# A change to a kernel

A Trainium2 kernel in raw Bass. Each change is traced through the code before it is run; then its result is given, and at the end why.

## The inputs

From the reference program:

~~~python
D_MODEL = 2048
BATCH = 1
SEQ = 256
DEPTH = 1
DEC_BATCH = 8
DEC_SEQ = 1
PAST_LEN = 2048
PAGE_SIZE = 128
S5_WIDTH = D_MODEL // 2
S5_GROUP = 16
S5_GROUPS = S5_WIDTH // S5_GROUP
S5_STATE = 64
HG_WIDTH = D_MODEL // 2
HG_HEAD_DIM = 128
HG_HEADS = HG_WIDTH // HG_HEAD_DIM
HG_CHUNK = 64
SPLIT_SIZES = (S5_WIDTH, HG_WIDTH, HG_WIDTH, HG_WIDTH, HG_WIDTH, D_MODEL, D_MODEL)
IN_COLS = sum(SPLIT_SIZES)
SPLIT_POINTS = tuple(np.cumsum(SPLIT_SIZES)[:-1].tolist())
N_GROUPS = 4
EXPERTS_PER_GROUP = 8
N_EXPERTS = N_GROUPS * EXPERTS_PER_GROUP
TOP_K = 2
D_EXPERT = 256
PLE_DIM = 256
DEEPNORM_ALPHA = (2 * DEPTH) ** 0.25
DEEPNORM_BETA = (8 * DEPTH) ** -0.25
LN_EPS = 1e-5
RMS_EPS = 1e-6
DT_MIN = 1e-3
DT_MAX = 1e-1
kernel_name = "s5_hgrn2_gated_parallel_hiermoe_decoder_step"
F32 = jnp.float32
~~~

The reference program's inputs, by name, type and shape:

~~~text
x_prompt: float32 [1, 256, 2048]
x_sample: float32 [8, 1, 2048]
p_prompt: float32 [1, 1, 256, 256]
p_sample: float32 [1, 8, 1, 256]
state_s5_re: float32 [1, 8, 64, 64]
state_s5_im: float32 [1, 8, 64, 64]
state_hgrn: float32 [1, 8, 8, 128, 128]
w_in: float32 [1, 2048, 9216]
s5_lambda_re: float32 [1, 64, 64]
s5_lambda_im: float32 [1, 64, 64]
s5_log_dt: float32 [1, 64]
s5_b_re: float32 [1, 64, 64, 16]
s5_b_im: float32 [1, 64, 64, 16]
s5_c_re: float32 [1, 64, 16, 64]
s5_c_im: float32 [1, 64, 16, 64]
s5_d: float32 [1, 1024]
s5_w_glu: float32 [1, 1024, 1024]
hg_lower_bounds: float32 [1, 1024]
hg_norm_gain: float32 [1, 128]
w_branch_a: float32 [1, 1024, 2048]
w_branch_b: float32 [1, 1024, 2048]
w_out: float32 [1, 2048, 2048]
ln1_gain: float32 [1, 2048]
ln1_bias: float32 [1, 2048]
w_group_router: float32 [1, 2048, 4]
b_group_router: float32 [1, 4]
w_expert_router: float32 [1, 2048, 32]
b_expert_router: float32 [1, 32]
w_exp_gate: float32 [1, 32, 2048, 256]
w_exp_up: float32 [1, 32, 2048, 256]
w_exp_down: float32 [1, 32, 256, 2048]
w_ple_proj: float32 [1, 256, 2048]
w_ple_gate: float32 [1, 2048, 2048]
ln2_gain: float32 [1, 2048]
ln2_bias: float32 [1, 2048]
~~~

## The kernel

This version passes the check below. Parts that the changes do not touch are left out, as marked.

~~~python
from contextlib import ExitStack
import numpy as np
import concourse.bass as bass
from concourse import mybir
F32 = mybir.dt.float32
F32R = mybir.dt.float32r
I32 = mybir.dt.int32
U32 = mybir.dt.uint32
ALU = mybir.AluOpType
ACT = mybir.ActivationFunctionType
AX_X = mybir.AxisListType.X
P = 128
D = 2048
KD = D // P
T = 256
NB = 8
NT = T + NB
# ... lines 18 to 21 left out
HEADS, HEAD = 8, 128
HG = 4
# ... lines 24 to 29 stand in the diff
PAIRS = [[2 * g, 2 * g + 1] for g in range(NEXP // 2)]
QUADS = [[WIDE + 4 * g + i for i in range(4)] for g in range((NEXP - WIDE) // 4)]
PLANS = [[[0, 1, 2, 3], [4, 5, 6, 7]] + QUADS[:2] + PAIRS[4:6] + QUADS[2:]] + [PAIRS] * 4
BLOCKS = [[[0, 1], [2, 3], [4, 5], [6, 7], [8]]] + [[[2 * b, 2 * b + 1] for b in range(len(PAIRS) // 2)]] * 4
# ... lines 34 to 39 left out
TOK = [(0, 128), (128, 128), (256, 8)]
NORM_ORDER = (2, 0, 1)
# ... lines 42 to 48 stand in the diff
    c[:, C_ID:C_ID + 128] = np.eye(128)
    c[:, C_LT:C_LT + 128] = r[:, None] < r[None, :]
    c[:, C_IO:C_IO + 128] = r[None, :]
    c[:, C_MJ:C_MJ + 4] = (r[:, None] // 32) == np.arange(4)
    c[:, C_MC:C_MC + 2] = ((r[:, None] // 16) % 2) == np.arange(2)
# ... lines 54 to 59 stand in the diff
            (s // (2 * w) == t // (2 * w)) & (s // w % 2 == 0) & (t // w % 2 == 1))
    return c
RD = 4
RH = 2
BLK_IN, BLK_GLU, BLK_BB, BLK_BA, BLK_O, BLK_END = 0, 18, 20, 24, 28, 32
N_IN, N_GLU, N_BB, N_BA, N_O, N_END = 0, 72, 76, 84, 92, 108
# ... lines 66 to 70 left out
def build(nc, t, outs):
# ... lines 72 to 74 left out
    R_XT = R_CONST + 17920
    R_Z = R_XT + KD * NT * 4
    ZSZ = KW * NT * 4
    R_GAB = R_Z + 5 * ZSZ
    R_RAW = R_GAB + 2 * KD * NT * 4
    R_HI = R_RAW + RD * 8192
    R_AR = R_HI + RH * 8192
    assert R_AR + 59776 <= end
    used_const = [R_CONST]
    def at(name, off, shape, dt=F32):
        return nc.alloc_sbuf_tensor_at(name, shape, dt, offset=off)
# ... lines 86 to 93 left out
    ident = const("ident", [P, 128])
# ... lines 95 to 102 left out
    masks = const("masks", [P, 8, 128])
# ... lines 104 to 118 left out
    stats = const("stats", [P, 3, 4, 6])
    mv = const("mv", [P, 3, 2])
    rstd = const("rstd", [P, 3])
    nmr = const("nmr", [P, 3])
    XT = at("XT", R_XT, [P, KD, NT])
    U = at("U", R_Z, [P, KW, NT])
    Q = at("Q", R_Z + ZSZ, [P, KW, NT])
    FG = at("FG", R_Z + 2 * ZSZ, [P, KW, NT])
    IV = at("IV", R_Z + 3 * ZSZ, [P, KW, NT])
    G = at("G", R_Z + 4 * ZSZ, [P, KW, NT])
# ... lines 129 to 138 left out
    BBT = at("BBT", R_AR + 32768, [P, 2, KW, 128])
    CT = at("CT", R_AR + 40960, [P, 2, KW, 128])
# ... lines 141 to 189 left out
    MH = at("MH", R_Z + ZSZ, [P, KD, NT], F32R)
    ML = at("ML", R_Z + 3 * ZSZ, [P, KD, NT], F32R)
# ... lines 192 to 198 left out
    atok = at("atok", R_Z, [P, 3, D])
# ... lines 200 to 205 left out
    SelT = at("SelT", R_AR + 47104, [P, 2, NT], F32R)
    outh = at("outh", R_AR + 16384, [P, 2, 512], F32R)
# ... lines 208 to 214 stand in the diff
    combg = at("combg", masks_at + 3072, [P, 2])
    ln2 = at("ln2", R_Z + 24576, [P, 2, D])
    ln2row = at("ln2row", finT_at, [16, 256])
    rowhi = at("rowhi", xs_at, [16, 256], F32R)
    rowlo = at("rowlo", xs_at + 1024, [16, 256], F32R)
# ... lines 220 to 225 stand in the diff
    wall = at("wall", R_AR + 47264, [P, 2, 36])
    diag = at("diag", sigtmp_at, [P, 2, NT])
# ... lines 228 to 272 left out
    with ExitStack() as ctx:
        def sem(name):
            return ctx.enter_context(nc.semaphore(name))
        bank = [ctx.enter_context(nc.psum_tensor(f"bank{n}", [P, 512], F32)) for n in range(8)]
        s_const, s_id, s_vec = sem("const_loaded"), sem("identity_loaded"), sem("vectors_loaded")
        s_mask = sem("level_masks_loaded")
        s_x = [sem("x_quarter0_loaded"), sem("x_quarter1_loaded"), sem("x_right_loaded")]
        s_par, s_bc = sem("s5_params_loaded"), sem("s5_bc_loaded")
# ... lines 281 to 287 stand in the diff
        sig_ready = sem("sigmoid_ready")
        misc_ready = sem("side_bank_ready")
# ... lines 290 to 310 left out
        h_fin, h_done = sem("hg_final"), sem("hg_done")
# ... lines 312 to 317 stand in the diff
        logT_done, logT_read = sem("logits_summed"), sem("logits_copied")
# ... lines 319 to 327 left out
        m_used = sem("expert_chunk_used")
        silu_done, hid_done, hidT_done = sem("silu_done"), sem("hidden_done"), sem("hidden_transposed")
        out_high, out_low = sem("expert_out_high"), sem("expert_out_low")
        f_var, f_sq, f_out = sem("final_variance"), sem("final_deviation"), sem("final_ready")
        y_out = sem("y_stored")
# ... lines 333 to 375 left out
        misc = {}
# ... lines 377 to 383 left out
        def next_block(rnd, g):
            blk, half, last = block_of(rnd, g)
            return blk + 1 if last and blk + 1 < len(BLOCKS[rnd]) else None
        m_at, m_size = {}, []
# ... lines 388 to 401 left out
        for rnd, plan in enumerate(PLANS):
            for g, experts in enumerate(plan):
                for s in range(4):
                    for i in range(len(experts)):
                        m_at["g", rnd, g, s, i] = len(m_size)
                        m_size.append(32)
                    if rnd == 0 and g in PLE_AT:
                        ple_places(PLE_AT[g], PLE_SLICE.get(s, ()))
# ... lines 410 to 417 stand in the diff
            h = [i for i, (n0, n1) in enumerate(pieces(rnd, g)) if n0 <= nb < n1][0]
            eng.wait_ge(m_used, m_at["d", rnd, g, h, len(PLANS[rnd][g]) - 1] + 1)
# ... lines 420 to 425 left out
        def side_read(eng, name):
            n, b, use = misc[name]
            eng.wait_ge(misc_read[b], use)
        def summed(eng, blk, m):
            if m < 3:
                eng.wait_ge(acc_ready, 3 * blk + m + 1)
                return
            for b0, n0, kqs in ((BLK_O, N_O, 4), (BLK_BA, N_BA, 2), (BLK_BB, N_BB, 2),
                                (BLK_GLU, N_GLU, 2), (BLK_IN, N_IN, 4)):
                if blk >= b0:
                    eng.wait_ge(chunk_used, n0 + kqs * (blk - b0 + 1))
# ... lines 437 to 439 left out
        def _(pe):
            ring = [4, 5, 6, 7]
            def side(name):
                b = ring[0]
                ring.append(ring.pop(0))
                uses[b] += 1
                misc[name] = (len(misc), b, uses[b])
                if uses[b] > 1:
                    pe.wait_ge(misc_read[b], uses[b] - 1)
                return bank[b]
            def stored(name):
                side_read(pe, name)
            def mm(out, w, x, start, stop):
                return nc.tensor.matmul(out, w, x, start=start, stop=stop)
# ... lines 454 to 517 left out
            def hgrn(hg, p):
# ... lines 519 to 538 left out
                if p in range(8):
# ... lines 540 to 543 left out
                    for hp in range(2):
# ... lines 545 to 547 left out
                        for q in range(4):
                            hh, c = 2 * hp + q // 2, q % 2
                            cs = slice(c * 128, (c + 1) * 128)
# ... lines 551 to 692 left out
            def dense(n0, n1, blk0, kqs, xh, xl, after=None, parts=(0, 0)):
                for n in range(n0, n1):
                    kq, blk = (n - n0) % kqs, blk0 + (n - n0) // kqs
# ... lines 696 to 744 left out
            def logits_by_token():
                b = side("log")
                pe.wait_ge(logT_read, 1)
                for tt, (t0, tn) in enumerate(TOK):
                    last = nc.tensor.transpose(b[0:tn, tt * 36:(tt + 1) * 36], logT[:, t0:t0 + tn],
                                               ident[0:36, 0:36])
# ... lines 751 to 757 stand in the diff
                for tt, (t0, tn) in enumerate(TOK):
                    cs = slice(tt * FIXED, (tt + 1) * FIXED)
                    for s in range(tt):
                        mm(b[0:tn, cs], ones[:, 0:tn], memn[:, s, 0:FIXED], s == 0, False)
                    mm(b[0:tn, cs], lowtri[0:tn, 0:tn], memn[0:tn, tt, 0:FIXED], tt == 0, True)
                for tt, (t0, tn) in enumerate(TOK):
                    last = mm(b[:, 3 * FIXED:3 * FIXED + NEXP], ones[0:tn, :], memn[0:tn, tt], tt == 0, tt == 2)
                last.then_inc(misc_ready, 1)
            def counts():
                b = side("rank")
                pe.wait_ge(oh_ready, 3)
                for tt, (t0, tn) in enumerate(TOK):
                    cs = slice(tt * NEXP, (tt + 1) * NEXP)
# ... lines 771 to 778 left out
            def banks_free(m):
                if downs[0]:
                    pe.wait_ge(out_low, 4 * downs[0] - 3 + m)
# ... lines 782 to 785 left out
            def ple_gate(cb, kq):
                c = m_at["pg", cb, kq]
                m_landed(pe, c)
                if cb == 0 and kq == 0:
                    pe.wait_ge(ht_done, KD)
                for m in range(4):
# ... lines 792 to 798 stand in the diff
                last.then_inc(m_used, 1)
            def ple_projection(cb):
                c = m_at["pp", cb]
                m_landed(pe, c)
# ... lines 803 to 809 stand in the diff
                last.then_inc(m_used, 1)
                ples[0] += 1
            def ple_tokens(cb):
                pe.wait_ge(ple_mul, 4 * cb + 4)
                for tt, (t0, tn) in enumerate(TOK):
# ... lines 815 to 832 left out
            def slots(rnd, g):
                ne = len(PLANS[rnd][g])
                blk, half, _ = block_of(rnd, g)
# ... lines 836 to 870 left out
            def scatter(rnd, g, nb):
                if nb == 0:
                    stored(("st", rnd, g))
                pe.wait_ge(out_low, 4 * (first_group[rnd] + g) + nb + 1)
                for tt, (t0, tn) in enumerate(TOK):
# ... lines 876 to 881 stand in the diff
                blk, place_in_block, _ = block_of(rnd, g)
                if place_in_block == 0 and (rnd, g) != (0, 0):
                    for u in range(5, 8):
                        stored(("ga", rnd, blk, u))
# ... lines 886 to 889 left out
                for s in range(4):
                    slot = [m_at["g", rnd, g, s, i] for i in range(ne)]
                    if (rnd, g) == (0, 0):
# ... lines 893 to 895 left out
                        stored(("ga", 0, 0, 2 * s + 1))
                    for i in range(ne):
                        m_landed(pe, slot[i])
                    for k in range(4):
                        kx = 4 * s + k
# ... lines 901 to 907 stand in the diff
                                last.then_inc(m_used, 1)
                    between(s)
            def down(rnd, g, after=None):
                ne = len(PLANS[rnd][g])
                width = 128 // ne
                stored(("hid", rnd, g))
                for h, (n0, n1) in enumerate(pieces(rnd, g)):
                    if after is not None and h:
                        for nb in range(*pieces(rnd, g)[h - 1]):
                            after(nb)
                    slot = [m_at["d", rnd, g, h, i] for i in range(ne)]
                    for i in range(ne):
                        m_landed(pe, slot[i])
                    for nb in range(n0, n1):
                        banks_free(nb)
                        for j in range(2):
                            for i in range(ne):
# ... lines 925 to 931 stand in the diff
                    for nb in range(*pieces(rnd, g)[-1]):
                        after(nb)
                downs[0] += 1
# ... lines 935 to 941 left out
            def expert_round(rnd):
                groups = len(PLANS[rnd])
# ... lines 944 to 948 left out
                for g in range(groups):
# ... lines 950 to 973 left out
                    if g:
                        down(rnd, g - 1)
                    if rnd == 0 and g in PLE_AT:
                        ple_tokens(PLE_AT[g])
# ... lines 978 to 984 stand in the diff
                    b = side(("row", again, r))
                    for q in range(2):
                        one = pick[:, 2 * r + q:2 * r + q + 1].to_broadcast([16, 128])
# ... lines 988 to 1000 stand in the diff
            def small_inputs():
                with nc.allow_non_contiguous_dma(reason="three short vectors, a feature on each partition"):
                    sp.dma_start(dskip[:, :], t["s5_d"][0].rearrange("(k p) -> p k", p=P)).then_inc(s_vec, 16)
                    sp.dma_start(lbraw[:, :], t["hg_lower_bounds"][0].rearrange("(k p) -> p k", p=P)).then_inc(
                        s_vec, 16)
                    sp.dma_start(gnorm[:, :], t["hg_norm_gain"][0].rearrange("(k p) -> p k", p=P)).then_inc(s_vec, 16)
                for i, n in enumerate(("s5_b_re", "s5_b_im")):
                    sp.dma_start(braw[:, i], t[n][0].rearrange("(t g) n c -> (g n) t c", g=2)).then_inc(s_bc, 16)
                for i, n in enumerate(("s5_c_re", "s5_c_im")):
                    sp.dma_start(craw[:, i], t[n][0].rearrange("(k g) c n -> (g c) k n", g=8)).then_inc(s_bc, 16)
                for i, n in enumerate(("state_s5_re", "state_s5_im")):
                    sp.dma_start(snat[:, i], t[n][0].rearrange("(r b) (t g) n -> (b t) r (g n)", r=2, g=2)).then_inc(
                        s_bc, 16)
                sp.dma_start(lowtri[:, :], cc[:, C_LT:C_LT + 128]).then_inc(s_const, 16)
                sp.dma_start(iota[:, :], cc[:, C_IO:C_IO + 128]).then_inc(s_const, 16)
                sp.dma_start(small[:, :], cc[:, C_MJ:C_MJ + 16]).then_inc(s_const, 16)
            sp.dma_start(ident[:, :], cc[:, C_ID:C_ID + 128]).then_inc(s_id, 16)
            for i, cs in enumerate((slice(0, D // 4), slice(D // 4, D // 2), slice(D // 2, D))):
                sp.dma_start(xtok[:, 0:2, cs], t["x_prompt"][0][:, cs].rearrange("(t p) d -> p t d", p=P)).then_inc(
                    s_x[i], 32)
                sp.dma_start(xtok[0:NB, 2, cs], t["x_sample"].rearrange("b a d -> (b a) d")[:, cs]).then_inc(
                    s_x[i], 16)
            sp.dma_start(dtn[:, :], t["s5_log_dt"][0].rearrange("(t g) -> t g", g=2)).then_inc(s_par, 16)
            for i, n in enumerate(("s5_lambda_re", "s5_lambda_im")):
                sp.dma_start(parnat[:, i, :], t[n][0].rearrange("(t g) n -> t (g n)", g=2)).then_inc(s_par, 16)
            for n in range(N_END):
                if n == 3:
                    small_inputs()
                if n >= RD:
                    sp.wait_ge(chunk_used, n - RD + 1)
                c = chunk(n)
# ... lines 1032 to 1039 stand in the diff
                    sp.wait_ge(chunk_used, N_END - RD + c - 4 + 1)
                else:
                    sp.wait_ge(chunk_used, N_END - RH + c - 8 + 1)
            def ple_load(cb, kqs):
# ... lines 1044 to 1058 stand in the diff
                def expert(g, i):
                    e = plan[g][i]
                    return bass.ds(e if e < FIXED else number[g][i], 1)
                def gate_up_load(g, s):
                    for i in range(len(plan[g])):
                        c = m_at["g", rnd, g, s, i]
# ... lines 1065 to 1082 stand in the diff
                        number[g] = [sp.value_load(order[0:1, e:e + 1], min_val=0, max_val=NEXP - 1)
                                     for e in plan[g]]
# ... lines 1085 to 1088 left out
                    if g:
                        down_load(g - 1)
# ... lines 1091 to 1102 stand in the diff
            with sp.If(more > 0):
                sp.wait_ge(y_out, 80)
# ... lines 1105 to 1107 left out
                sp.wait_ge(y_out, 160)
            sp.wait_ge(y_out, 80)
        @block.gpsimd
        def _(pool):
            def state_view(x, h):
                return x[0, :, h].rearrange("b k v -> k b v")
            for k in range(KD):
                side_read(pool, ("x", k))
                nc.gpsimd.tensor_tensor(XL[:, k, :], XT[:, k, :], XH[:, k, :].bitcast(F32),
                                        ALU.subtract).then_inc(xt_done, 1)
            pool.wait_ge(trig_done, 3)
            for n, w in enumerate(LEVELS[:-1]):
                cr = Pr[:, :, w - 1:w].to_broadcast([P, NST, w])
                ci = Pi[:, :, w - 1:w].to_broadcast([P, NST, w])
                for i, (dst, x, y, op) in enumerate(((Pr, cr, ci, ALU.subtract), (Pi, ci, cr, ALU.add))):
                    tmp = ptmp[:, :, 0:w]
                    new = dst[:, :, w:2 * w]
                    nc.gpsimd.tensor_tensor(tmp, Pr[:, :, 0:w], x, ALU.mult).then_inc(tab_part, 1)
                    nc.gpsimd.tensor_tensor(new, Pi[:, :, 0:w], y, ALU.mult).then_inc(tab_part, 1)
                    pool.wait_ge(tab_part, 4 * n + 2 * i + 2)
                    nc.gpsimd.tensor_tensor(new, tmp, new, op).then_inc(tab_done, 2)
# ... lines 1129 to 1135 stand in the diff
                               finT[:, ri, :]).then_inc(st_out, 16)
            pool.wait_ge(outT, 2)
            for ri in range(2):
                pool.dma_start(outs[5 + ri][0].rearrange("(r b) (t g) n -> (b t) r (g n)", r=2, g=2),
# ... lines 1140 to 1145 left out
            for h in range(HEADS):
                hg, hh = divmod(h, HG)
                pool.wait_ge(h_new, h + 1)
                pool.dma_start(state_view(outs[7], h), stS[:, h % 2]).then_inc(h_sto[h % 2], 16)
                if h + 2 < HEADS:
                    pool.wait_ge(misc_ready, misc[("os", hg, hh)][0] + 1)
# ... lines 1152 to 1157 left out
            pool.wait_ge(chunk_used, N_BB)
            pool.dma_start(ptok[:, 0:2, :], t["p_prompt"][0, 0].rearrange("(t p) c -> p t c", p=P)).then_inc(
                p_ld, 16)
            pool.dma_start(ptok[0:NB, 2, :], t["p_sample"][0].rearrange("b a c -> (b a) c")).then_inc(p_ld, 32)
            pool.wait_ge(chunk_used, N_BA)
# ... lines 1163 to 1173 left out
            for i, n in enumerate(("ln2_gain", "ln2_bias")):
                pool.dma_start(ln2row[8 * i:8 * i + 8, :], t[n][0].rearrange("(r n) -> r n", r=8)).then_inc(ln2_ld, 16)
            pool.wait_ge(chunk_used, N_END)
            nc.gpsimd.memset(hS[:, :, :].bitcast(F32), 0.0).then_inc(zeroed, 1)
# ... lines 1178 to 1188 stand in the diff
                n, b, use = misc[name]
                act.wait_ge(misc_ready, n + 1)
                return bank[b], misc_read[b]
            for k in range(KD):
                b, read = side(("x", k))
                nc.scalar.activation(XH[:, k, :], b[:, 0:NT], ACT.Copy).then_inc(xh_done, 1)
                if k == 7:
                    act.wait_ge(landed[0], 16)
                    nc.scalar.activation(hi[:, 0, :], raw[:, 0, :], ACT.Copy).then_inc(hi_done, 1)
            act.wait_ge(s_par, 48)
            nc.scalar.activation(dtn[:, :], dtn[:, :], ACT.Exp).then_inc(dt_exp, 1)
            def high(n):
                s = split_count(n)
                act.wait_ge(landed[n % RD], 16 * (n // RD + 1))
                if s >= RH:
                    prev = n - RH if n - RH >= N_GLU or n < N_GLU else 4 * SPLIT_IN - RH + (n - N_GLU)
                    act.wait_ge(chunk_used, prev + 1)
                nc.scalar.activation(hi[:, s % RH, :], raw[:, n % RD, :], ACT.Copy).then_inc(hi_done, 1)
            def hgrn(hg, p):
                what, hh = p if isinstance(p, tuple) else (p, None)
                if p == 0:
                    for c in range(2):
                        b, read = side(("v", hg, c))
                        nc.scalar.activation(vtok[:, c].rearrange("p h v -> p (h v)"), b[:, :],
                                             ACT.Copy).then_inc(read, 1)
                    act.wait_ge(h_zero, 2)
                    for name, dst, quads in (("sv", svq, (0, 64)), ("sk", skq, (0, 32))):
                        b, read = side((name, hg))
                        for r0 in quads:
                            nc.scalar.activation(dst[r0:r0 + NB, :], b[0:NB, :], ACT.Copy).then_inc(h_kvh, 1)
                if p == 8:
                    for c in range(2):
                        b, read = side(("k", hg, c))
                        nc.scalar.activation(ktok[:, c].rearrange("p h v -> p (h v)"), b[:, :],
                                             ACT.Copy).then_inc(read, 1)
# ... lines 1224 to 1244 left out
            for c in range(N_GLU):
# ... lines 1246 to 1258 left out
                if c == 5 or c == 6:
                    for ri in range(2):
                        for half in range(2):
                            b, read = side((c, ri, half))
                            dst = (BBT, CT)[c - 5][:, ri, half * 4:half * 4 + 4, :].rearrange("p k n -> p (k n)")
# ... lines 1264 to 1285 left out
                if c % 4 == 3:
                    for m in range(4):
                        J = blk * 4 + m
                        summed(act, blk, m)
                        src = bank[m][:, 0:NT]
# ... lines 1291 to 1295 left out
                        dst = (U, Q, FG, IV, G)[z][:, j] if z < 5 else (
# ... lines 1297 to 1366 left out
            def ple_sigmoid(cb):
                if cb:
                    act.wait_ge(misc_ready, misc["ple", cb - 1, 2][0] + 1)
                for m in range(4):
                    if m < 3:
                        act.wait_ge(ple_sum, 3 * cb + m + 1)
                    else:
                        act.wait_ge(m_used, m_at["pg", cb, 3] + 1)
                    nc.scalar.activation(plebuf[:, m, :], bank[m][:, 0:NT], ACT.Sigmoid).then_inc(ple_sig, 1)
            def slots(rnd, g):
                b, read = side(("st", rnd, g))
                nc.scalar.activation(SelT[:, g % 2, :], b[:, 0:NT], ACT.Copy).then_inc(read, 1)
# ... lines 1379 to 1385 left out
            def gather(rnd, blk, u):
                b, read = side(("ga", rnd, blk, u))
                n = 128 * len(BLOCKS[rnd][blk])
                for k in range(2 * u, 2 * u + 2):
                    cs = slice(k % 2 * 256, k % 2 * 256 + n)
# ... lines 1391 to 1393 left out
            def store(rnd, g):
                for nb in range(4):
                    down_done(act, rnd, g, nb)
                    if nb >= 2:
                        act.wait_ge(misc_ready, misc["sc", rnd, g, nb - 2, 2][0] + 1)
                    elif first_group[rnd] + g:
                        act.wait_ge(misc_ready, misc[("sc", *group_before(rnd, g), nb + 2, 2)][0] + 1)
# ... lines 1401 to 1406 stand in the diff
            def turn(rnd, g):
                b, read = side(("hid", rnd, g))
                nc.scalar.activation(hidT[:, :, :].rearrange("p j s -> p (j s)"), b[:, 0:256], ACT.Copy).then_inc(
                    read, 1)
# ... lines 1411 to 1417 stand in the diff
                    nxt = next_block(rnd, g)
                    early = 6 if nxt is not None else 0
                    if (rnd, g) == (0, groups - 1):
                        act.wait_ge(ln2_ld, 32)
                        act.wait_ge(misc_ready, misc["ple", 3, 2][0] + 1)
                        nc.scalar.activation(pick[:, :], ident[0:16, 0:16], ACT.Copy)
                        nc.scalar.activation(rowhi[:, :], ln2row[:, :], ACT.Copy).then_inc(row_high, 1)
# ... lines 1425 to 1432 left out
                    if (rnd, g) == (0, groups - 1):
# ... lines 1434 to 1436 left out
                    if rnd == 0 and g in PLE_AT:
# ... lines 1438 to 1444 stand in the diff
                    if r == 0:
                        gate_up_done(act, *((4, len(PLANS[4]) - 1) if again else (0, len(PLANS[0]) - 1)))
                    nc.scalar.activation(ln2[:, r // 4, (r % 4) * 512:(r % 4 + 1) * 512], b[:, :],
                                         ACT.Copy).then_inc(read, 1)
            def final_norm(again):
                act.wait_ge(f_var, again + 1)
                nc.scalar.activation(rstd[:, :], rstd[:, :], ACT.Sqrt).then_inc(f_sq, 1)
# ... lines 1452 to 1462 left out
        def _(dve):
            v = nc.vector
            count = [0]
            told = flagf[:, 1:2]
# ... lines 1467 to 1471 left out
            def side(name):
                n, b, use = misc[name]
                dve.wait_ge(misc_ready, n + 1)
                return bank[b], misc_read[b]
# ... lines 1476 to 1557 left out
            def output_matrix():
# ... lines 1559 to 1561 left out
                for ri in range(2):
                    dst = yblk[:, ri].rearrange("p t c -> p (t c)").rearrange("p (k g n) -> p k g n", g=2, n=64)
# ... lines 1564 to 1566 left out
            def last_powers(i, steps):
# ... lines 1568 to 1572 left out
                dst, x, y, op = ((Pr, cr, ci, ALU.subtract), (Pi, ci, cr, ALU.add))[i]
# ... lines 1574 to 1669 left out
            def level(hg, i):
# ... lines 1671 to 1676 left out
                def half(x, u):
# ... lines 1678 to 2036 left out
            def select(rnd, blk):
                plan = PLANS[rnd]
                groups = BLOCKS[rnd][blk]
# ... lines 2040 to 2200 left out
            def ple_add(cb):
                for tt, (t0, tn) in enumerate(TOK):
                    b, read = side(("ple", cb, tt))
                    cs = slice(cb * 512, (cb + 1) * 512)
# ... lines 2205 to 2220 left out
            def scatter(rnd, g, nb):
                for tt, (t0, tn) in enumerate(TOK):
                    b, read = side(("sc", rnd, g, nb, tt))
                    cs = slice(nb * 512, (nb + 1) * 512)
                    v.tensor_tensor(atok[0:tn, tt, cs], atok[0:tn, tt, cs], b[0:tn, :], ALU.add).then_inc(read, 1)
                if nb == 3:
                    for tt in range(3):
                        side_read(dve, ("sc", rnd, g, nb, tt))
            def store(rnd, g, nb):
                dve.wait_ge(out_high, 4 * (first_group[rnd] + g) + nb + 1)
                v.tensor_tensor(outl[:, nb % 2, :], bank[nb][:, :], outh[:, nb % 2, :].bitcast(F32),
                                ALU.subtract).then_inc(out_low, 1)
# ... lines 2233 to 2251 left out
            def expert_round(rnd):
                groups = len(PLANS[rnd])
                if rnd:
# ... lines 2255 to 2260 left out
                    dve.wait_ge(misc_ready, misc["cg", rnd - 1, len(PLANS[rnd - 1]) - 1][0] + 1)
                    select(rnd, 0)
                    select(rnd, 1)
                for g in range(groups):
                    if (rnd, g) == (0, 1):
                        dve.wait_ge(zeroed, 6)
                    if (rnd, g) == (0, groups - 1):
                        dve.wait_ge(row_high, 1)
                        v.tensor_tensor(rowlo[:, :], ln2row[:, :], rowhi[:, :].bitcast(F32),
                                        ALU.subtract).then_inc(row_low, 1)
# ... lines 2271 to 2282 left out
                if rnd == 0:
                    last_give_back(groups - 1)
                else:
                    give_back(rnd, groups - 1)
            tail = sem("final_chain")
            done = [0]
# ... lines 2289 to 2317 stand in the diff
                    final_link(v.bn_aggr(mv[0:tn, tt, :], stats[0:tn, tt, :, :].rearrange("p a b -> p (a b)")))
                dve.wait_ge(tail, done[0])
                for tt, (t0, tn) in enumerate(TOK):
                    last = v.tensor_scalar(rstd[0:tn, tt:tt + 1], mv[0:tn, tt, 1:2], LN_EPS, None, ALU.add)
                    if tt < 2:
                        final_link(last)
                last.then_inc(f_var, 1)
# ... lines 2325 to 2333 stand in the diff
                            if step == 0:
                                v.scalar_tensor_tensor(out=ynorm[0:tn, tt, cs], in0=atok[0:tn, tt, cs],
# ... lines 2336 to 2345 stand in the diff
            more = dve.value_load(flag[0:1, 0:1], min_val=0, max_val=1)
            with dve.If(more > 0):
                for rnd in range(1, len(PLANS)):
# ... lines 2349 to 2354 stand in the diff
        "s5_w_glu", "hg_lower_bounds", "hg_norm_gain", "w_branch_a", "w_branch_b", "w_out", "ln1_gain",
        "ln1_bias", "w_group_router", "b_group_router", "w_expert_router", "b_expert_router", "w_exp_gate",
        "w_exp_up", "w_exp_down", "w_ple_proj", "w_ple_gate", "ln2_gain", "ln2_bias"]
_OUTS = [(1, T, D), (NB, 1, D), (1, 1, 64, 64), (1, 1, 64, 64), (1, 1, HEADS, 128, 128),
         (1, NB, 64, 64), (1, NB, 64, 64), (1, NB, HEADS, 128, 128)]
def kernel(**inputs):
# ... lines 2361 to 2368 left out
    outs = [nc.dram_tensor(f"out_{i}", shape, F32, kind="ExternalOutput").ap() for i, shape in enumerate(_OUTS)]
# ... lines 2370 to 2372 left out
~~~

## The check

Each version is built for the chip and then run in the instruction-level simulator with its race detector on. The run must end, and the outputs must be finite and agree with the reference within bounds. A version can fail by a data race, a semaphore race, a deadlock, NaN or inf, wrong values, a read of memory that it has not written, or a refusal by the build. The simulator fills memory that was never written with NaN and refuses most reads of bytes that still belong to an earlier tile. The race detector takes semaphore waits and drains, with what follows from them, as order. Queue order serves between TensorE's matmuls and transposes, except in the row-tile case below; on another engine it does not order a compute instruction's write after an earlier compute instruction's read, whatever the distance. It also counts as data races, when nothing orders them, two engines on one PSUM bank and 32-partition quadrant, reads included; two matmuls from different row tiles of one tiling mode into one bank and quadrant; and two Pool instructions in which different Q7 cores both read or both write the same 16 partitions, the cores being counted from each operand's start partition. A wait on an engine's compute instruction covers its earlier compute instructions. Most reads of SBUF or PSUM bytes last written under another tensor's name are refused, padding included.

## Change 1, to the kernel above

~~~diff
--- before.py
+++ after.py
@@ -24,6 +24,7 @@
 GROUPS, EPG, FE = 4, 8, 256
 NEXP = GROUPS * EPG
 RM = 10
+EXTRA = 2
 FILLERS = (40, 20)
 FIXED = 8
 WIDE = 12
@@ -42,7 +43,8 @@
 LEVELS = [1, 2, 4, 8, 16, 32, 64]
 C_ID, C_LT, C_IO, C_MJ, C_MC, C_MB, C_MQ = 0, 128, 256, 384, 388, 390, 392
 C_MASK = 400
-C_END = C_MASK + 8 * 128
+C_SEL = C_MASK + 8 * 128
+C_END = C_SEL + 128
 def shape_constants():
     r = np.arange(128)
     c = np.zeros((128, C_END), np.float32)
@@ -54,6 +56,7 @@
     c[:, C_MB:C_MB + 2] = (r[:, None] // 64) == np.arange(2)
     c[:, C_MQ:C_MQ + 8] = (r[:, None] % 32) == np.arange(8)
     c[:, C_MASK:C_MASK + 128] = np.eye(128)
+    c[0:NB, C_SEL:C_SEL + 128] = r[None, :] // 16 == np.arange(NB)[:, None]
     for n, w in enumerate(LEVELS):
         s, t = r[:, None], r[None, :]
         c[:, C_MASK + (n + 1) * 128:C_MASK + (n + 2) * 128] = (
@@ -208,7 +211,8 @@
     outl = at("outl", R_AR + 20480, [P, 2, 512], F32R)
     Xg = at("Xg", R_Z + 24576, [P, KD, 256])
     mslot = [at(f"mslot{n}", off, [P, 2048]) for n, off in enumerate(
-        [R_GAB + 8192 * q for q in range(4)] + [R_RAW + 8192 * q for q in range(4)] + [R_HI, R_HI + 8192])]
+        [R_GAB + 8192 * q for q in range(4)] + [R_RAW + 8192 * q for q in range(4)] + [R_HI, R_HI + 8192] +
+        [R_Z + 8192 * (q + 1) for q in range(EXTRA)])]
     gsil = at("gsil", masks_at, [P, FE])
     hid = at("hid", masks_at + 1024, [P, FE])
     hidT = at("hidT", masks_at + 2048, [P, 2, 128])
@@ -220,6 +224,12 @@
     pick = at("pick", fin_at, [16, 16], F32R)
     ynorm = at("ynorm", R_GAB, [P, 3, D])
     logT = at("logT", R_Z + 40960, [36, NT])
+    srows = at("srows", R_AR + 50272, [P, 128])
+    syn = at("syn", R_AR + 50272 + 512, [P, 128])
+    svecs = at("svecs", R_AR + 50272 + 1024, [P, 2, 128])
+    ssel = at("ssel", R_AR + 49216, [NB, 128])
+    sums2 = at("sums2", R_AR + 49216 + 544, [P, 2])
+    sscal = at("sscal", R_AR + 49216 + 512, [NB, 2])
     wrb = at("wrb", R_AR + 43264, [P, KD, 36])
     lnrow = at("lnrow", R_AR + 45568, [KD, 2, 128])
     wsum = at("wsum", R_AR + 46720, [P, 2, 36])
@@ -281,7 +291,7 @@
         ln_ld, p_ld, r_ld, ln2_ld = sem("ln1_loaded"), sem("p_loaded"), sem("router_loaded"), sem("ln2_loaded")
         row_high, row_low = sem("norm_rows_high"), sem("norm_rows_low")
         landed = [sem(f"chunk_landed{s}") for s in range(RD)]
-        m_land = [sem(f"expert_chunk_landed{n}") for n in range(RM)]
+        m_land = [sem(f"expert_chunk_landed{n}") for n in range(RM + EXTRA)]
         hi_done, lo_done, chunk_used = sem("high_done"), sem("low_done"), sem("chunk_used")
         acc_ready = sem("tile_summed")
         acc_read = [sem(f"bank{m}_read") for m in range(4)]
@@ -312,6 +322,8 @@
         hpre, stat_done = sem("h_pre_ready"), sem("stats_taken")
         ln_var, ln_sq, ln_nmr = sem("variance"), sem("deviation"), sem("ln_scalars")
         gained = sem("gained")
+        f_spread, f_turned, f_small = sem("sample_scalars_ready"), sem("sample_rows_spread"), sem("sample_rows_stored")
+        f_vecs = sem("spread_gain_and_bias_loaded")
         norm_act = sem("normalized")
         w_gained, diag_ready = sem("router_weights_scaled"), sem("diagonals_ready")
         ht_mul, ht_done = sem("features_normalized"), sem("features_ready")
@@ -410,8 +422,10 @@
                 if g:
                     down_places(rnd, g - 1)
             down_places(rnd, len(plan) - 1)
+        def lane(c):
+            return c if c < RM + EXTRA else (c - EXTRA) % RM
         def m_landed(eng, c):
-            eng.wait_ge(m_land[c % RM], sum(m_size[x] for x in range(c % RM, c + 1, RM)))
+            eng.wait_ge(m_land[lane(c)], sum(m_size[x] for x in range(c + 1) if lane(x) == lane(c)))
         def gate_up_done(eng, rnd, g):
             eng.wait_ge(m_used, m_at["g", rnd, g, 3, len(PLANS[rnd][g]) - 1] + 1)
         def down_done(eng, rnd, g, nb):
@@ -751,7 +765,7 @@
                 last.then_inc(misc_ready, 1)
             def keep_clock(n):
                 for i in range(n):
-                    mm(bank[0][:, 0:NT], MH[:, i % 4, 0:128], MH[:, i % 4, :], True, True)
+                    mm(bank[0][:, 0:NT], ML[:, i % 4, 0:128], ML[:, i % 4, :], True, True)
             def fixed_counts():
                 b = side("fixed")
                 pe.wait_ge(oh_ready, 2)
@@ -792,7 +806,7 @@
                     if kq == 0:
                         banks_free(m)
                     for k in range(4):
-                        last = mm(bank[m][:, 0:NT], mslot[c % RM][:, k * 512 + m * 128:k * 512 + (m + 1) * 128],
+                        last = mm(bank[m][:, 0:NT], mslot[lane(c)][:, k * 512 + m * 128:k * 512 + (m + 1) * 128],
                                   HT[:, 4 * kq + k], kq == 0 and k == 0, kq == 3 and k == 3)
                     if kq == 3 and m < 3:
                         last.then_inc(ple_sum, 1)
@@ -803,7 +817,7 @@
                 for m in range(4):
                     pe.wait_ge(ple_sig, 4 * cb + m + 1)
                     for k in range(2):
-                        last = mm(bank[m][:, 0:NT], mslot[c % RM][:, k * 512 + m * 128:k * 512 + (m + 1) * 128],
+                        last = mm(bank[m][:, 0:NT], mslot[lane(c)][:, k * 512 + m * 128:k * 512 + (m + 1) * 128],
                                   pT[:, k], k == 0, k == 1)
                     if m < 3:
                         last.then_inc(ple_prod, 1)
@@ -876,6 +890,20 @@
                     b = side(("sc", rnd, g, nb, tt))
                     mm(b[0:tn, :], SelT[:, g % 2, t0:t0 + tn], outh[:, nb % 2, :], True, False)
                     mm(b[0:tn, :], SelT[:, g % 2, t0:t0 + tn], outl[:, nb % 2, :], False, True).then_inc(misc_ready, 1)
+            def last_scatter(g, nb):
+                cs = slice(nb * 512, (nb + 1) * 512)
+                if nb == 0:
+                    stored(("st", 0, g))
+                banks = []
+                for tt, (t0, tn) in enumerate(TOK):
+                    banks.append(side(("sc", 0, g, nb, tt)))
+                    stored(("sc", 0, g - 1, nb, tt))
+                    mm(banks[tt][0:tn, :], ident[0:tn, 0:tn], atok[0:tn, tt, cs], True, False)
+                pe.wait_ge(out_low, 4 * g + nb + 1)
+                for tt, (t0, tn) in enumerate(TOK):
+                    mm(banks[tt][0:tn, :], SelT[:, g % 2, t0:t0 + tn], outh[:, nb % 2, :], False, False)
+                    mm(banks[tt][0:tn, :], SelT[:, g % 2, t0:t0 + tn], outl[:, nb % 2, :], False,
+                       True).then_inc(misc_ready, 1)
             def gate_up(rnd, g, between):
                 ne = len(PLANS[rnd][g])
                 width = 128 // ne
@@ -901,7 +929,7 @@
                         for i in range(ne):
                             rows = slice(width * i, width * (i + 1))
                             x = place_in_block * 128 + width * i
-                            w = mslot[slot[i] % RM].rearrange("p (i k f) -> p k i f", k=4, i=2)
+                            w = mslot[lane(slot[i])].rearrange("p (i k f) -> p k i f", k=4, i=2)
                             last = mm(bank[4][rows, :].rearrange("p (i f) -> p i f", i=2),
                                       Xg[:, kx, x:x + width], w[:, k], kx == 0, kx == 15)
                             if k == 3:
@@ -925,7 +953,7 @@
                                 rows = slice(width * i, width * (i + 1))
                                 at_ = (j * (n1 - n0) + nb - n0) * 512
                                 last = mm(bank[nb][rows, :], hidT[:, j, rows],
-                                          mslot[slot[i] % RM][:, at_:at_ + 512], j == 0, j == 1)
+                                          mslot[lane(slot[i])][:, at_:at_ + 512], j == 0, j == 1)
                                 if nb == n1 - 1 and j == 1:
                                     last.then_inc(m_used, 1)
                 if after is not None:
@@ -978,7 +1006,10 @@
                     turn(rnd, g)
                 for nb in range(4):
                     scatter(rnd, groups - 2, nb)
-                down(rnd, groups - 1, lambda nb: scatter(rnd, groups - 1, nb))
+                if rnd:
+                    down(rnd, groups - 1, lambda nb: scatter(rnd, groups - 1, nb))
+                else:
+                    down(rnd, groups - 1, lambda nb: last_scatter(groups - 1, nb))
             def norm_rows(again):
                 pe.wait_ge(row_low, 1)
                 for r in range(8):
@@ -988,13 +1019,20 @@
                         mm(b[:, q * 256:(q + 1) * 256], one, rowhi[:, :], True, False)
                         last = mm(b[:, q * 256:(q + 1) * 256], one, rowlo[:, :], False, True)
                     last.then_inc(misc_ready, 1)
+            def spread_sample_scalars(again):
+                b = side(("samples", again))
+                pe.wait_ge(f_vecs, 16 * 17)
+                pe.wait_ge(f_spread, again + 1)
+                mm(b[:, 0:2], ssel[:, :], sscal[:, :], True, True).then_inc(misc_ready, 1)
             expert_round(0)
+            spread_sample_scalars(0)
             pe.wait_ge(flag_ready, 1)
             more = pe.value_load(flag[0:1, 0:1], min_val=0, max_val=1)
             with pe.If(more > 0):
                 for rnd in range(1, len(PLANS)):
                     expert_round(rnd)
                 norm_rows(1)
+                spread_sample_scalars(1)
         @block.sync
         def _(sp):
             cc = t["consts"]
@@ -1032,8 +1070,12 @@
                 sp.dma_start(raw[:, n % RD, :].rearrange("p (k n) -> p k n", k=c.shape[1]), c).then_inc(
                     landed[n % RD], 16)
             def slot_free(c):
-                if c >= RM:
+                if c >= 2 * RM + EXTRA:
                     sp.wait_ge(m_used, c - RM + 1)
+                elif c >= RM + EXTRA:
+                    sp.wait_ge(m_used, c - RM - EXTRA + 1)
+                elif c >= RM:
+                    sp.wait_ge(chunk_used, N_END)
                 elif c < 4:
                     sp.wait_ge(a_lo, 9)
                 elif c < 8:
@@ -1044,15 +1086,15 @@
                 for kq in kqs:
                     c = m_at["pg", cb, kq]
                     slot_free(c)
-                    sp.dma_start(mslot[c % RM].rearrange("p (k n) -> p k n", k=4),
+                    sp.dma_start(mslot[lane(c)].rearrange("p (k n) -> p k n", k=4),
                                  t["w_ple_gate"][0].rearrange("(k p) n -> p k n", p=P)[
-                                     :, 4 * kq:4 * kq + 4, cb * 512:(cb + 1) * 512]).then_inc(m_land[c % RM], 16)
+                                     :, 4 * kq:4 * kq + 4, cb * 512:(cb + 1) * 512]).then_inc(m_land[lane(c)], 16)
                 if 3 in kqs:
                     c = m_at["pp", cb]
                     slot_free(c)
-                    sp.dma_start(mslot[c % RM][:, 0:1024].rearrange("p (k n) -> p k n", k=2),
+                    sp.dma_start(mslot[lane(c)][:, 0:1024].rearrange("p (k n) -> p k n", k=2),
                                  t["w_ple_proj"][0].rearrange("(k p) n -> p k n", p=P)[
-                                     :, :, cb * 512:(cb + 1) * 512]).then_inc(m_land[c % RM], 16)
+                                     :, :, cb * 512:(cb + 1) * 512]).then_inc(m_land[lane(c)], 16)
             def expert_round(rnd):
                 plan = PLANS[rnd]
                 number = {}
@@ -1065,18 +1107,18 @@
                         slot_free(c)
                         for half, name in enumerate(("w_exp_gate", "w_exp_up")):
                             src = t[name][0, expert(g, i)].rearrange("o (p k) f -> p (o k) f", p=P)
-                            dst = mslot[c % RM][:, 1024 * half:1024 * (half + 1)]
+                            dst = mslot[lane(c)][:, 1024 * half:1024 * (half + 1)]
                             sp.dma_start(dst.rearrange("p (k f) -> p k f", k=4),
-                                         src[:, 4 * s:4 * s + 4, :]).then_inc(m_land[c % RM], 16)
+                                         src[:, 4 * s:4 * s + 4, :]).then_inc(m_land[lane(c)], 16)
                 def down_load(g):
                     for h, (n0, n1) in enumerate(pieces(rnd, g)):
                         for i in range(len(plan[g])):
                             c = m_at["d", rnd, g, h, i]
                             slot_free(c)
                             src = t["w_exp_down"][0, expert(g, i)].rearrange("o (j p) d -> p (o j) d", p=P)
-                            dst = mslot[c % RM][:, 0:1024 * (n1 - n0)]
+                            dst = mslot[lane(c)][:, 0:1024 * (n1 - n0)]
                             sp.dma_start(dst.rearrange("p (j d) -> p j d", j=2),
-                                         src[:, :, 512 * n0:512 * n1]).then_inc(m_land[c % RM], 16)
+                                         src[:, :, 512 * n0:512 * n1]).then_inc(m_land[lane(c)], 16)
                 for g in range(len(plan)):
                     if plan[g][0] >= FIXED:
                         sp.wait_ge(order_ready, 1)
@@ -1091,12 +1133,16 @@
                 down_load(len(plan) - 1)
             expert_round(0)
             def store_rows(again):
-                for tt, (t0, tn) in enumerate(TOK):
-                    dst = outs[0][0, t0:t0 + tn, :] if tt < 2 else outs[1].rearrange("b a d -> (b a) d")
-                    for half in range(2 if tt < 2 else 1):
-                        cs = slice(1024 * half, 1024 * (half + 1)) if tt < 2 else slice(0, D)
-                        sp.wait_ge(f_out, 6 * again + (2 * tt + half + 1 if tt < 2 else 6))
+                sp.wait_ge(f_turned, again + 1)
+                sp.dma_start(srows[:, :], atok[0:NB, 2, :]).then_inc(f_small, 16)
+                for tt, (t0, tn) in enumerate(TOK[0:2]):
+                    dst = outs[0][0, t0:t0 + tn, :]
+                    for half in range(2):
+                        cs = slice(1024 * half, 1024 * (half + 1))
+                        sp.wait_ge(f_out, 5 * again + 2 * tt + half + 1)
                         sp.dma_start(dst[:, cs], ynorm[0:tn, tt, cs]).then_inc(y_out, 16)
+                sp.wait_ge(f_out, 5 * again + 5)
+                sp.dma_start(outs[1].rearrange("b a (c j) -> (b a c) j", c=16), syn[:, :]).then_inc(y_out, 16)
             store_rows(0)
             sp.wait_ge(flag_ready, 1)
             more = sp.value_load(flag[0:1, 0:1], min_val=0, max_val=1)
@@ -1129,7 +1175,7 @@
                     pool.wait_ge(tab_done, 4 * n + 2 * i + 2)
             pool.wait_ge(xt_used, NST)
             pool.wait_ge(outT, 1)
-            pool.dma_start(masks[:, :, :], t["consts"][:, C_MASK:C_END].rearrange("p (h n) -> p h n", h=8)).then_inc(
+            pool.dma_start(masks[:, :, :], t["consts"][:, C_MASK:C_SEL].rearrange("p (h n) -> p h n", h=8)).then_inc(
                 s_mask, 16)
             for ri in range(2):
                 pool.dma_start(outs[2 + ri].rearrange("a b (t g) n -> (a b t) (g n)", g=2),
@@ -1178,11 +1224,18 @@
             for buf in range(2):
                 nc.gpsimd.memset(sels[:, buf, :].bitcast(F32), 0.0).then_inc(zeroed, 1)
             pool.wait_ge(flag_ready, 1)
+            pool.wait_ge(m_used, RM + EXTRA)
             for tt in range(3):
                 nc.gpsimd.memset(atok[:, tt, :], 0.0).then_inc(zeroed, 1)
             pool.wait_ge(st_out, 16 * 6)
             for i in range(2):
                 pool.wait_ge(h_sto[i], 16 * 4)
+            pool.wait_ge(misc_ready, misc["ple", 3, 2][0] + 1)
+            pool.dma_start(ssel[:, :], t["consts"][0:NB, C_SEL:C_SEL + 128]).then_inc(f_vecs, 16)
+            for i, n in enumerate(("ln2_gain", "ln2_bias")):
+                for b in range(NB):
+                    pool.dma_start(svecs[16 * b:16 * b + 16, i, :], t[n][0].rearrange("(c j) -> c j", c=16)).then_inc(
+                        f_vecs, 16)
         @block.scalar
         def _(act):
             def side(name):
@@ -1401,6 +1454,20 @@
                     else:
                         act.wait_ge(sel_ready, 2)
                     nc.scalar.activation(outh[:, nb % 2, :], bank[nb][:, :], ACT.Copy).then_inc(out_high, 1)
+            def copy_sums(g, nb):
+                for tt, (t0, tn) in enumerate(TOK):
+                    b, read = side(("sc", 0, g, nb, tt))
+                    nc.scalar.activation(atok[0:tn, tt, nb * 512:(nb + 1) * 512], b[0:tn, :],
+                                         ACT.Copy).then_inc(read, 1)
+            def last_store(g):
+                for nb in range(4):
+                    down_done(act, 0, g, nb)
+                    if nb < 2:
+                        act.wait_ge(misc_ready, misc["sc", 0, g - 1, nb + 2, 2][0] + 1)
+                    nc.scalar.activation(outh[:, nb % 2, :], bank[nb][:, :], ACT.Copy).then_inc(out_high, 1)
+                    if nb:
+                        for done in ((0, 1) if nb == 1 else (nb,)):
+                            copy_sums(g, done)
             def silu(rnd, g):
                 gate_up_done(act, rnd, g)
                 nc.scalar.activation(gsil[:, :], bank[4][:, 0:FE], ACT.Silu).then_inc(silu_done, 1)
@@ -1411,7 +1478,7 @@
             def expert_round(rnd):
                 groups = len(PLANS[rnd])
                 if rnd == 1:
-                    act.wait_ge(f_out, 6)
+                    act.wait_ge(f_out, 5)
                 for u in range(8):
                     gather(rnd, 0, u)
                 for g in range(groups):
@@ -1438,7 +1505,10 @@
                         ple_sigmoid(PLE_AT[g])
                     turn(rnd, g)
                 store(rnd, groups - 2)
-                store(rnd, groups - 1)
+                if rnd:
+                    store(rnd, groups - 1)
+                else:
+                    last_store(groups - 1)
             def norm_rows(again):
                 for r in range(8):
                     b, read = side(("row", again, r))
@@ -2289,29 +2359,23 @@
             def final_link(ins):
                 done[0] += 1
                 ins.then_inc(tail, 1)
+            def last_statistics(g, nb):
+                for tt, (t0, tn) in enumerate(TOK):
+                    side_read(dve, ("sc", 0, g, nb, tt))
+                    final_link(v.bn_stats(stats[0:tn, tt, nb, :], atok[0:tn, tt, nb * 512:(nb + 1) * 512]))
             def row_statistics(nb):
                 for tt, (t0, tn) in enumerate(TOK):
                     final_link(v.bn_stats(stats[0:tn, tt, nb, :], atok[0:tn, tt, nb * 512:(nb + 1) * 512]))
             def last_give_back(g):
                 store(0, g, 0)
                 store(0, g, 1)
-                scatter(0, g, 0)
-                scatter(0, g, 1)
-                side_read(dve, ("sc", 0, g, 0, 2))
-                side_read(dve, ("sc", 0, g, 0, 1))
-                side_read(dve, ("sc", 0, g, 0, 0))
-                row_statistics(0)
+                last_statistics(g, 0)
+                last_statistics(g, 1)
                 store(0, g, 2)
-                for tt in range(3):
-                    side_read(dve, ("sc", 0, g, 1, tt))
-                row_statistics(1)
-                scatter(0, g, 2)
+                last_statistics(g, 2)
                 store(0, g, 3)
-                for tt in range(3):
-                    side_read(dve, ("sc", 0, g, 2, tt))
-                row_statistics(2)
-                scatter(0, g, 3)
-                row_statistics(3)
+                last_statistics(g, 3)
+                v.memset(told, 0.0).then_inc(f_turned, 1)
             def final_norm(again):
                 dve.wait_ge(tail, done[0])
                 for tt, (t0, tn) in enumerate(TOK):
@@ -2325,9 +2389,11 @@
                 dve.wait_ge(f_sq, again + 1)
                 final_link(v.reciprocal(rstd[:, :], rstd[:, :]))
                 dve.wait_ge(tail, done[0])
+                final_link(v.tensor_copy(sscal[:, 0:1], mv[0:NB, 2, 0:1]))
+                v.tensor_copy(sscal[:, 1:2], rstd[0:NB, 2:3]).then_inc(f_spread, 1)
                 for r in range(5, 8):
                     side_read(dve, ("row", again, r))
-                for tt, (t0, tn) in enumerate(TOK):
+                for tt, (t0, tn) in enumerate(TOK[0:2]):
                     for step in range(2):
                         for half in range(2):
                             cs = slice(1024 * half, 1024 * (half + 1))
@@ -2336,10 +2402,20 @@
                                                        scalar=mv[0:tn, tt, 0:1], in1=ln2[0:tn, 0, cs],
                                                        op0=ALU.subtract, op1=ALU.mult).then_inc(gained, 1)
                             else:
-                                dve.wait_ge(gained, 6 * again + 2 * tt + half + 1)
+                                dve.wait_ge(gained, 5 * again + 2 * tt + half + 1)
                                 v.scalar_tensor_tensor(out=ynorm[0:tn, tt, cs], in0=ynorm[0:tn, tt, cs],
                                                        scalar=rstd[0:tn, tt:tt + 1], in1=ln2[0:tn, 1, cs],
                                                        op0=ALU.mult, op1=ALU.add).then_inc(f_out, 1)
+                b, read = side(("samples", again))
+                v.tensor_copy(sums2[:, :], b[:, 0:2]).then_inc(read, 1)
+                dve.wait_ge(f_small, 16 * again + 16)
+                dve.wait_ge(f_vecs, 16 * 17)
+                side_read(dve, ("samples", again))
+                v.scalar_tensor_tensor(out=syn[:, :], in0=srows[:, :], scalar=sums2[:, 0:1], in1=svecs[:, 0, :],
+                                       op0=ALU.subtract, op1=ALU.mult).then_inc(gained, 1)
+                dve.wait_ge(gained, 5 * again + 5)
+                v.scalar_tensor_tensor(out=syn[:, :], in0=syn[:, :], scalar=sums2[:, 1:2], in1=svecs[:, 1, :],
+                                       op0=ALU.mult, op1=ALU.add).then_inc(f_out, 1)
             expert_round(0)
             final_norm(0)
             dve.wait_ge(flag_ready, 1)
@@ -2349,6 +2425,8 @@
                     expert_round(rnd)
                 for nb in range(4):
                     row_statistics(nb)
+                dve.wait_ge(tail, done[0])
+                v.memset(told, 0.0).then_inc(f_turned, 1)
                 final_norm(1)
 _INS = ["x_prompt", "x_sample", "p_prompt", "p_sample", "state_s5_re", "state_s5_im", "state_hgrn", "w_in",
         "s5_lambda_re", "s5_lambda_im", "s5_log_dt", "s5_b_re", "s5_b_im", "s5_c_re", "s5_c_im", "s5_d",
~~~

### Trace

1. The diff, in order.
- `EXTRA = 2`, and constant columns `C_SEL` of 128 with `r // 16 == b` in rows 0..7.
- `mslot` gains two slots at R_Z+8192 and R_Z+16384. New tensors are `srows`, `syn`, `svecs`, `ssel`, `sums2` and `sscal`, in R_AR+49216..52320.
- `m_land` has 12 semaphores. `f_spread`, `f_turned`, `f_small` and `f_vecs` are new. `lane(c)` replaces `c % RM`.
- `keep_clock` reads ML instead of MH.
- PE: `last_scatter` seeds the sum from `atok`, and `spread_sample_scalars` is added.
- SP: `slot_free` and `store_rows` change. Pool: a `m_used` wait and 17 loads are added.
- ACT: `copy_sums`, `last_store` and `f_out` 5. DVE: `last_statistics`, samples handled on 128 partitions, and `told` memsets.

2. Slot recurrence. Chunk 9 has lane 9, 10 has lane 10, 11 has lane 11, 12 has (12-2)%10 = 0, 21 has 9, and 22 has 0. `slot_free(12)` waits `m_used` 1, so chunk 0 is used. `slot_free(21)` waits 10, so chunk 9 is used. `slot_free(22)` waits 13, so chunk 12 is used, the last holder of lane 0. Lanes 10 and 11 are used once. `m_landed` sums the sizes of all chunks of the same lane, and each slot has its own semaphore, so each wait is the full total for the DMAs so far. This closes.

3. Bytes of the extra slots. With ZSZ = 8·264·4 = 8448, MH is R_Z+8448..25344 and the slots are R_Z+8192..24576, which is exactly `atok[:, 1]` and `atok[:, 2]`. Could the load hit a live MH? `sp.wait_ge(chunk_used, N_END)` waits for the last dense chunk, and the PE reads that come before it are covered. The only printed later reader of MH was `keep_clock`, which now reads ML.

4. Could `keep_clock` read ML bytes that carry another name? ML[:, 0:4] is R_Z+25344..29568. Xg starts at R_Z+24576 and overlaps it; `logT` at 40960 does not. Xg is filled by ACT in `gather`, which waits on a PE `misc_ready`. If the fillers come before the gather on PE, their reads are covered and ML is still the last writer. The calls are left out. Fillers stand by the counts and the selection, ahead of `gate_up(0, 0)`, as far as the definitions show. This stays a small open risk.

5. Pool memsets of `atok`. `pool.wait_ge(m_used, RM + EXTRA)` is 12, so chunks 0..11 were read by PE, the landed DMAs included. Deadlock? Group (0,0) has 16 gate/up chunks and needs no `atok`. DVE waits `zeroed` 6 only at g = 1, and 1+2+3 = 6. It closes.

6. `last_scatter` on PE. `stored(("sc", 0, g - 1, nb, tt))` waits for the DVE addition to these `atok` columns before PE reads them, and covers the DVE's earlier work. The last PLE addition comes earlier: ACT already waits for `ple, 3, 2` at the last group before its row work. The fp32 identity product uses start True; the two F32R products follow with start False and stop True on the last. The operands are SBUF and the output is PSUM. For tn = 8 the first has K = 8 and the others K = 128, which are different tiling modes rather than different row tiles of one. TensorE queue order serves.

7. Handshakes of the last group, nb 0..3. ACT nb 0 waits `sc` of g-1 nb 2, then writes outh[0]. Nb 1 waits nb 3, writes outh[1], then runs `copy_sums(0)` and `copy_sums(1)`. PE `last_scatter(0)` needs `out_low` 4g+1, which DVE `store(0, g, 0)` gives. `last_scatter(1)` may need nb 0's banks back; they come after ACT's nb 1 copy, which needs the down matmul of nb 1. That is already issued, whether the pieces are one or two columns wide. Nb 2 overwrites outh[0] after `copy_sums(0)` waited for all three sums. DVE overwrites outl[0] in `store(0, g, 2)` after `last_statistics(g, 0)` waited on those reads. Nb 3 behaves alike with nb 1: DVE `store(0, g, 3)` needs `copy_sums(2)`, which ACT runs in nb 2 before waiting on nb 3, and `last_scatter(2)` needs `out_low` 4g+3. No cycle.

8. ACT writing `atok`. The copy waits `misc_ready` of the product that read `atok`, itself behind the DVE additions. `last_statistics` waits `misc_read` of each bank before `bn_stats`. Increments of one `misc_read` by DVE and later ACT are serialised by the `side` wait of PE. This closes.

9. `told` memset and `srows`. The memset increments `f_turned` after all `side_read` waits, so SP's load is after every ACT copy; the last `out_low` chain also orders older writes to `told`. In the second pass `dve.wait_ge(tail, done[0])` stands before it. The load moves `atok[0:8, 2, :]` of [8, 2048] into [128, 128]: 16384 elements each. Dim 0 carries the partitions on both sides and nothing runs past a row. In order, row b column 128c+j lands in partition 16b+c. Is a copy with unequal shapes accepted? No printed line refuses it, and the Trainium skill does not say for the builder; the DMA page's rule on partitions in dim 0 is met. A modest risk.

10. Values of the sample path. `ssel[b, p]` is 1 for p // 16 = b, so `ssel.T @ sscal` gives partition 16b+c the mean and rstd of row b. `svecs` partition 16b+c holds gain[128c..]. `syn` leaves through `(b a c) j`, the same order. The pool posts 1+16 loads, 272, equal to `16 * 17`, and both PE and DVE wait the full total.

11. Scalars. `mv` and `rstd` are read after `tail` waits. The second copy's `f_spread` covers the first. `sums2` is read after `side_read` of ("samples"), whose `read` the copy itself increments. The final two operations start at partition 0 with SBUF inputs. `syn` in place waits `gained` 5.

12. Counts. `gained` and `f_out` run 1..4 for the prompt and 5 for the samples; with `again` they run 6..10. ACT's round 1 waits 5. `y_out` is 4+1 stores = 80, as the unchanged wait says. The srows DMA is finished (`f_small`) before DVE leaves `final_norm(0)`, so later additions to `atok` cannot race it. In the second pass `f_small` 32 matches. Syn's rewrite follows SP's `y_out` 80 through the round 1 loads.

13. Region R_AR+49216..52320. SelT ends at 47104+2112 = 49216, so `ssel` starts just past it. ssel takes 512 bytes, sscal 8 at +512, sums2 8 at +544: disjoint. srows, syn and svecs are 512+512+1024 from 50272. The former tenants are in left-out lines. The loads wait `misc["ple", 3, 2]`, `st_out` and `h_sto`, which fits PLE buffers and state stores as tenants. SP's srows and DVE's sscal come later still. Nothing printed reuses the range in rounds 1 to 4.

14. Mask load: `C_MASK:C_SEL` is 1024 columns for h=8, as before.

15. Weighing. No fault is met in the printed lines. The riskiest new access is the load into `mslot` 10 and 11 over MH and later `atok`; `chunk_used` N_END closes the first side and `m_used` 12 the second. What remains open is the [8, 2048] to [128, 128] copy, the hidden tenants and the filler position. The forecast is a pass.

Verdict before the run: it passes the check (chance of passing: 73 in 100).

### Result

The version passed the check. It also gave the right result on a Trainium2 chip.

## Why change 1 passed

A near version failed with a data race:

~~~text
PsumBankConflict: PSUM bank conflict (core 0): Activation READ(bank5) and the earlier DVE READ(bank5) both use PSUM bank 5, partitions 0-31, and nothing orders them: the earlier instruction is DVE instruction #1202 and engine Activation is only synchronized with DVE instructions through #1200.
Prior Instruction I-30965 : DVE BNStats wait:S[side_bank_ready]>=320 out=[dt.float32@stats_66_set:[[72, 128], [1, 6]]] in=[dt.float32@bank5_set:[[512, 128], [1, 512]]]  update:S[side_bank5_read]++1
[cut]
~~~

From that version to this one (the hunks that bear on the fault; 4 others are left out):

~~~diff
--- before.py
+++ after.py
@@ -1462,5 +1459,5 @@
                     b, read = side(("sc", 0, g, nb, tt))
                     nc.scalar.activation(atok[0:tn, tt, nb * 512:(nb + 1) * 512], b[0:tn, :],
-                                         ACT.Copy).then_inc(f_copied, 1)
+                                         ACT.Copy).then_inc(read, 1)
             def last_store(g):
                 for nb in range(4):
@@ -2365,6 +2362,6 @@
             def last_statistics(g, nb):
                 for tt, (t0, tn) in enumerate(TOK):
-                    b, read = side(("sc", 0, g, nb, tt))
-                    v.bn_stats(stats[0:tn, tt, nb, :], b[0:tn, :]).then_inc(read, 1)
+                    side_read(dve, ("sc", 0, g, nb, tt))
+                    final_link(v.bn_stats(stats[0:tn, tt, nb, :], atok[0:tn, tt, nb * 512:(nb + 1) * 512]))
             def row_statistics(nb):
                 for tt, (t0, tn) in enumerate(TOK):
~~~

The easiest place to break is the side bank holding each last-group sum, because both Activation and DVE need its contents.

In the near version, `copy_sums` read the bank and incremented `f_copied`, while DVE ran `v.bn_stats(stats[0:tn, tt, nb, :], b[0:tn, :])` on the bank itself. Both waited only on PE's sum. The message names Activation READ(bank5) against the BNStats #1202 READ(bank5), with Activation synchronized only through #1200. The Activation reader is likely the `copy_sums` copy of that same sum.

The rule comes from the check's statement and the PSUM skill page: two engines on one bank and 32-partition quadrant must be ordered, reads included. The page measures read-against-read collisions as a hardware error with mostly wrong data.

Here Activation is the only engine reading a finished sum from the bank, and its copy does `.then_inc(read, 1)`. DVE first runs `side_read(dve, ("sc", 0, g, nb, tt))`, then takes `bn_stats` from `atok` in SBUF. That one wait orders the `atok` read after the copy. Through the wait in PE's `side`, the same semaphore also hands the bank back to PE, so `f_copied` is not needed.

The trace in hindsight. The forecast was right. Step 8 decided it: `last_statistics` waits `misc_read` of each bank before `bn_stats`, and the printed read is of `atok`. It did not say that this also keeps DVE off the PSUM bank, which is what the near version got wrong; step 15 ranked the extra weight slots as riskiest instead.

Step 6 supports the last PLE addition with Activation's wait on `misc["ple", 3, 2]`, which covers PE's product, not DVE's addition; that order rests on left-out lines. Step 4 guessed the filler position, and step 13 the former tenants. The pass settles those for the simulator, and shows that the [8, 2048] to [128, 128] copy of step 9 is accepted; the chip result was right as well.

To carry over. When a change makes a second engine use a matmul result, check that the two engines never read the same PSUM bank and quadrant unordered; here one engine copies it out and the other waits for that copy, then reads SBUF.
